# A change to a kernel

A Trainium2 kernel in raw Bass. Each change is traced through the code before it is run; then its result is given, and at the end why.

## The inputs

From the reference program:

~~~python
D_MODEL = 1024
BATCH = 1
SEQ = 256
DEPTH = 2
EPS = 1e-6
HG_HEADS = 4
HG_HEAD_DIM = 128
HG_DIM = HG_HEADS * HG_HEAD_DIM
GLA_HEADS = 4
GLA_DK = 64
GLA_DV = 128
GLA_KDIM = GLA_HEADS * GLA_DK
GLA_VDIM = GLA_HEADS * GLA_DV
GLA_RANK = 16
GLA_TAU = 16.0
LA_CHUNK = 64
NSA_HEADS = 8
NSA_KV_GROUPS = 2
NSA_REP = NSA_HEADS // NSA_KV_GROUPS
NSA_DH = 64
NSA_DIM = NSA_HEADS * NSA_DH
NSA_KV_DIM = NSA_KV_GROUPS * NSA_DH
CMP_STRIDE = 16
CMP_BLK = 2 * CMP_STRIDE
CMP_HID = 128
SLC_BLK = 64
N_SEL = 16
WIN = 512
Q_BLOCK = 128
ROPE_THETA = 500000.0
ROT_DIM = NSA_DH // 4
N_BRANCH = 3
FF_DIM = ((8 * D_MODEL // 3 + 255) // 256) * 256
IN_SPLITS = (HG_DIM, HG_DIM, HG_DIM, HG_DIM,
             GLA_KDIM, GLA_KDIM, GLA_VDIM, GLA_RANK, GLA_VDIM,
             NSA_DIM, NSA_KV_DIM, NSA_KV_DIM, NSA_KV_DIM, NSA_KV_DIM, NSA_KV_DIM, NSA_KV_DIM,
             3 * NSA_HEADS,
             N_BRANCH * D_MODEL)
IN_COLS = sum(IN_SPLITS)
CHUNK = 64
N_ODD = DEPTH // 2
def setup_inputs(seed=0):
    out = dict(first_inputs(seed))
    for name, value in second_inputs(seed + 1).items():
        if name != "x":
            out[name + "_2"] = value
    return out
def setup_inputs(seed=0):
    import zlib
    import numpy as np
    out = dict(_drawn_inputs(seed))
    spreads = {}
    factors = {'hg_lb': 2.908,
     'hg_norm_g': 4.204,
     'gla_norm_g': 3.474,
     'cmp_pos_k': 22.271,
     'pool_scale_2': 3.583,
     'rel_bias_2': 4.864,
     'ssm_conv_b_2': 5.849,
     'ssm_D_2': 3.702,
     'ssm_norm_w_2': 3.419,
     'moe_b_group_2': 17.644,
     'moe_b_expert_2': 22.626,
     'cmp_pos_v': 2.886,
     'norm2_g': 3.132}
    for name, (base, spread) in spreads.items():
        noise = np.random.default_rng([zlib.crc32(name.encode()), seed]).standard_normal(out[name].shape)
        drawn = base * np.exp(spread * noise) if base else spread * noise
        out[name] = __import__('jax').numpy.asarray(drawn.astype(out[name].dtype))
    for name, factor in factors.items():
        out[name] = (out[name] * factor).astype(out[name].dtype)
    return out
~~~

## The kernel

This version passes the check below. Parts that the changes do not touch are left out, as marked.

~~~python
from contextlib import ExitStack
import numpy as np
import concourse.bass as bass
from concourse import mybir
ALU = mybir.AluOpType
ACT = mybir.ActivationFunctionType
F32 = mybir.dt.float32
U32 = mybir.dt.uint32
AX_X = mybir.AxisListType.X
P = 128
T = 256
TT = T // P
D = 1024
KD = D // P
# ... lines 15 to 18 left out
BLOCKS = 8
UNIT = BLOCKS * P
RING = 4
BANK = 512
HG_H, HG_D = 4, 128
GLA_H, GLA_DK, GLA_DV, GLA_RANK = 4, 64, 128, 16
GLA_TAU = 16.0
NSA_H, NSA_G, NSA_DH = 8, 2, 64
CMP_STRIDE, CMP_BLK, CMP_HID = 16, 32, 128
NCMP = T // CMP_STRIDE - 1
ROT = NSA_DH // 4
THETA = 500000.0
N_BR = 3
FF = 2816
KF = FF // P
LEVELS = 7
CHUNK = 64
POOL_WINDOWS = (2, 4, 8, 16)
ATT_H, ATT_DH = 8, 64
REL = 256
SSM_IN = 2048
KS = SSM_IN // P
SSM_H, SSM_P, SSM_G, SSM_N, SSM_CONV = 32, 64, 8, 128, 4
KX = (SSM_IN + 2 * SSM_G * SSM_N) // P
E_G, E_PER = 4, 8
E_N = E_G * E_PER
RT = E_G + E_N
def columns(spec):
    at, out = 0, {}
# ... lines 48 to 51 left out
CONST, N_CONST = columns([
# ... lines 53 to 66 left out
IN_AT = {}
# ... lines 68 to 74 left out
UNITS1 = [("hf", 4), ("hq", 4), ("hi", 4), ("hog", 4), ("gq", 2), ("gk", 2), ("gv", 4), ("misc", 1), ("gog", 4),
          ("nkc", 2), ("nvc", 2), ("nks", 2), ("nkw", 2), ("nq", 4), ("nvsw", 2), ("w1k", 2), ("w1v", 2),
# ... lines 77 to 83 stand in the diff
    k, n = w.shape
    return w.reshape(k // P, P, n // P, P).transpose(2, 0, 1, 3).reshape(-1, P, P)
# ... lines 86 to 91 stand in the diff
    return np.broadcast_to(v.reshape(1, -1), (P, v.size))
def pack(spec, total, parts, dtype=np.float32):
    out = np.zeros((P, total), dtype)
    for name, a in parts.items():
        at, n = spec[name]
# ... lines 97 to 100 left out
def stream_hybrid(w_in, w1k, w1v, br_hg, br_gla, br_nsa, w_out, wg, wu, wd):
    def cols(name):
        at, n = IN_AT[name]
        return w_in[:, at:at + n]
    def twice(name):
        w = cols(name).reshape(D, NSA_G, 1, NSA_DH)
        return np.concatenate([w, w], axis=2).reshape(D, 2 * P)
    feature = lambda w: units_of(weight_blocks(w))
    misc = np.zeros((D, P), w_in.dtype)
# ... lines 110 to 112 left out
    mgate, mix = feature(cols("mgate")), []
    for b, w in enumerate((br_hg, br_gla, br_nsa)):
# ... lines 115 to 124 stand in the diff
    for name, n in UNITS1:
# ... lines 126 to 137 stand in the diff
    s_, t_ = i[:, None], i[None, :]
    upper = (s_ <= t_).astype(np.float32)
    ones = np.ones((P, P), np.float32)
    zeros = np.zeros((P, P), np.float32)
    rot = np.zeros((P, P), np.float32)
    half = ROT // 2
    for base in (0, NSA_DH):
# ... lines 145 to 152 left out
    for base in (0, NSA_DH):
# ... lines 154 to 158 left out
    count = np.stack([w / np.minimum(np.arange(16) + 1, w) for w in POOL_WINDOWS]).astype(np.float32)
# ... lines 160 to 175 left out
        self.sem, self.n, self.base = sem, 0, 0
# ... lines 177 to 181 left out
        self.eng, self.count = eng, count
# ... lines 183 to 187 left out
        self.dram, self.raw, self.high, self.low, self.raw_full = dram, raw, high, low, raw_full
        self.unit_done, self.high_done, self.split = unit_done, high_done, split
        self.place, self.loads, self.base, self.limit = 0, [0] * RING, 0, None
    def load(self, sp, index, slot):
        src = self.dram[index, :, :] if isinstance(index, int) else \
            self.dram[bass.ds(index, 1), :, :].rearrange("o p n -> p (o n)")
        sp.dma_start(self.raw[:, slot, :], src).then_inc(self.raw_full[slot], 16)
    def round_high(self, act, slot):
        return act.copy(self.high[:, slot, :], self.raw[:, slot, :])
    def take_low(self, dve, slot):
        return dve.tensor_tensor(self.low[:, slot, :], self.raw[:, slot, :], self.high[:, slot, :].bitcast(F32),
                                 ALU.subtract)
    def claim(self, n):
        return Units(self, n)
class Units:
    def __init__(self, ring, n):
        self.ring, self.first, self.n = ring, ring.place, n
        self.done0, self.split0, self.high0 = ring.unit_done.n, ring.split.n, ring.high_done.n
# ... lines 206 to 210 left out
        self.more = [ring.limit is None or self.first + i + RING < ring.limit for i in range(n)]
# ... lines 212 to 214 left out
        ring.split.n += n
        ring.high_done.n += n
# ... lines 217 to 224 stand in the diff
            s = (self.first + i) % RING
            act.wait_ge(*self.done(i))
            act.wait_ge(self.ring.raw_full[s], 16 * self.turn[i])
            self.ring.round_high(act, s).then_inc(self.ring.high_done.sem, 1)
    def vector(self, dve, i):
        if self.more[i]:
            dve.wait_ge(self.ring.high_done.sem, self.high0 + i + 1)
            self.ring.take_low(dve, (self.first + i) % RING).then_inc(self.ring.split.sem, 1)
    def sync(self, sp, which=None):
        for i in range(self.n) if which is None else which:
            if self.load_more[i]:
                sp.wait_ge(self.ring.split.sem, self.split0 + i + 1)
                self.ring.load(sp, self.ring.base + (self.first + i + 2 * RING), (self.first + i) % RING)
def three_products(pe, out, stationary, moving, start, stop, **more):
    (sh, sl), (mh, ml) = stationary, moving
    pe.matmul(out, sh, mh, start=start, stop=False, **more)
    pe.matmul(out, sl, mh, start=False, stop=False, **more)
    return pe.matmul(out, sh, ml, start=False, stop=stop, **more)
class Product:
    def __init__(self, units, block0, tiles, kt, banks, token_major=False):
        self.units, self.block0, self.kt, self.banks, self.token_major = units, block0, kt, banks, token_major
# ... lines 246 to 255 left out
    def units_of(self, j):
        lo = self.block0 + 2 * j * self.kt
        hi = lo + self.pairs[j][3] * self.kt
        return range(lo // BLOCKS, hi // BLOCKS)
# ... lines 260 to 268 left out
    def tensor(self, pe, x, j):
        b, before, done, tiles = self.pairs[j]
        if before:
            pe.wait_ge(self.banks.read[b], before)
        blk = self.block0 + 2 * j * self.kt
# ... lines 274 to 288 stand in the diff
                    high, low = self.units.arrived(pe, blk // BLOCKS)
                at = blk % BLOCKS * P
                ins = three_products(pe, self.banks.ps[:, b, m * T:(m + 1) * T], (high[:, at:at + P], low[:, at:at + P]),
                                     (xh[:, k, :], xl[:, k, :]), k == 0, k == self.kt - 1)
                if blk % BLOCKS == BLOCKS - 1:
                    ins.then_inc(self.units.ring.unit_done.sem, 1)
                elif m == tiles - 1 and k == self.kt - 1:
                    ins.then_inc(self.banks.done.sem, 1)
# ... lines 297 to 299 left out
        self.ps, self.read, self.done, self.n = ps, read, done, n
# ... lines 301 to 306 left out
def hybrid_and_moe(nc, stream, const_in, par1_in, lb_in, par2_in, ada_in, c_in, bias_in, x_in, out):
    with ExitStack() as everywhere:
# ... lines 309 to 314 left out
        def sb(name, shape, scope=everywhere, dt=F32):
            return scope.enter_context(nc.sbuf_tensor(name, shape, dt))
        ps = everywhere.enter_context(nc.psum_tensor("ps", [P, 8, BANK], F32))
        raw = sb("raw", [P, RING, UNIT])
        high = sb("high", [P, RING, UNIT], dt=F32R)
        low = sb("low", [P, RING, UNIT], dt=F32R)
        const = sb("const", [P, N_CONST])
        par1 = sb("par1", [P, N_PAR1])
# ... lines 323 to 328 left out
        sq = sb("sq", [P, KD, T])
        stat = sb("stat", [P, 4, T])
        small = sb("small", [P, 2, 8])
# ... lines 332 to 340 left out
        ident, ones = C("ident"), C("ones")
        ring = Ring(stream, raw, high, low, [sem(f"raw_full{i}") for i in range(RING)], signal("unit_done"),
                    signal("high_done"), signal("unit_split"))
        banks = Banks(ps, [sem(f"bank_read{i}") for i in range(4)], signal("bank_done"), 4)
# ... lines 345 to 347 left out
        dve_step, act_step, pool_step = signal("dve_step"), signal("act_step"), signal("pool_step")
        squares, summed, variance, deviation = (signal(n) for n in ("squares", "summed", "variance", "deviation"))
        to_pe, to_pe2, to_act, to_act2, to_dve, to_dve2, to_pool = (
            signal(n) for n in ("for_tensor", "for_tensor2", "for_scalar", "for_scalar2", "for_vector",
                                "for_vector2", "for_gpsimd"))
# ... lines 353 to 358 left out
        def tell(ins, count):
            return ins.then_inc(count.sem, count.one())
# ... lines 361 to 376 left out
                def _(sp):
                    for s in range(RING):
                        sp.wait_ge(ring.raw_full[s], 16 * (ring.loads[s] + 1))
            with new_block() as block:
                @block.sync
                def _(sp):
                    for s in range(RING):
                        sp.sem_clear(ring.raw_full[s])
            with new_block() as block:
                @block.sync
                def _(sp):
                    for s in range(RING):
                        sp.sem_inc(ring.raw_full[s], 16)
                    sp.sem_inc(ring.high_done.sem, RING)
                    sp.sem_inc(ring.split.sem, RING)
# ... lines 392 to 411 left out
            def _(dve):
                for s in range(RING):
                    dve.wait_ge(ring.high_done.sem, s + 1)
                    ring.take_low(dve, s).then_inc(ring.split.sem, 1)
        ring.loads = [1] * RING
        ring.high_done.n = ring.split.n = RING
# ... lines 418 to 459 left out
        def residual_product(n_units, kt, x, gate=None, mods=None):
# ... lines 461 to 467 left out
                def _(sp):
                    for i in range(n_units):
                        if mods is not None:
                            mods.sync(sp, IN_SWIGLU + i)
                        w.sync(sp, [i])
                @block.tensor
                def _(pe):
                    for j in range(KD // 2):
                        prod.tensor(pe, x, j)
                @block.scalar
                def _(act):
                    for i in range(n_units):
                        w.scalar(act, i)
# ... lines 481 to 506 left out
        branches = ExitStack()
        hf = sb("hf", [P, HG_H, T], branches)
        hq = sb("hq", [P, HG_H, T], branches)
        hk = sb("hk", [P, HG_H, T], branches)
        hv = sb("hv", [P, TT, 512], branches)
        hog = sb("hog", [P, 4, T], branches)
        gq = sb("gq", [P, 2, T], branches)
        gk = sb("gk", [P, 2, T], branches)
# ... lines 515 to 521 stand in the diff
        vc = sb("vc", [P, 2, T], branches)
        vsw = sb("vsw", [P, TT, 2 * P], branches)
        yh = sb("yh", [P, 3, 4, T], branches, F32R)
        yl = sb("yl", [P, 3, 4, T], branches, F32R)
        W = sb("W", [P, 3, 4 * T], branches)
        scores = sb("scores", [P, 8, P], branches)
        cross = sb("cross", [P, 4, P], branches)
        with new_block() as block:
            @block.sync
            def _(sp):
                sp.dma_start(lb[:, :], lb_in).then_inc(loaded, 16)
                sp.wait_ge(loaded, 16 * 4)
# ... lines 534 to 549 left out
            def _(act):
                act.wait_ge(to_act.sem, to_act.base + 1)
                act.activation(lbw[:, 3, :], lbw[:, 1, :], ACT.Exp)
                tell(act.activation(lbw[:, 4, :], lbw[:, 2, :], ACT.Exp), to_dve)
                act.wait_ge(to_act.sem, to_act.base + 2)
                tell(act.activation(lbw[:, 0, :], lbw[:, 5, :], ACT.Ln), to_dve)
        class Projections:
            def __init__(self):
# ... lines 558 to 564 stand in the diff
            def take(self, n):
                self.mine = range(self.mine.stop, self.mine.stop + n)
                return self.mine
            def units(self, p):
# ... lines 569 to 572 left out
            def tensor(self, pe, p):
                _, prod, j = self.pairs[p]
                prod.tensor(pe, h, j)
            def scalar(self, act, p):
# ... lines 577 to 580 left out
                if name in ("hq", "hog", "gog"):
                    dst = {"hq": hq, "hog": hog, "gog": gog}[name]
                    acc = prod.wait(act, j)
                    act.activation(dst[:, 2 * j:2 * j + 2, :], acc.rearrange("p (m t) -> p m t", m=2), ACT.Silu) \
                        .then_inc(prod.read(j), 1)
                self.w.scalar(act, units[-1])
            def vector(self, dve, p):
                name, prod, j = self.pairs[p]
                units = self.units(p)
                for i in units[:-1]:
                    self.w.vector(dve, i)
                if name not in ("hq", "hog", "gog"):
# ... lines 593 to 600 stand in the diff
                        dst = {"hi": hv, "gv": gv, "nvsw": vsw}[name]
                        ins = dve.tensor_copy(dst[:, :, j * 2 * P:(j + 1) * 2 * P], acc3)
# ... lines 603 to 606 left out
                    ins.then_inc(prod.read(j), 1)
# ... lines 608 to 612 left out
                def _(sp):
                    proj.sync(sp)
                @block.tensor
                def _(pe):
                    for p in mine:
                        proj.tensor(pe, p)
                @block.scalar
                def _(act):
                    for p in mine:
                        proj.scalar(act, p)
                @block.vector
                def _(dve):
                    for p in mine:
                        proj.vector(dve, p)
# ... lines 627 to 635 left out
        def prepare_hgrn(layer, proj, n):
# ... lines 637 to 639 left out
            with new_block() as block:
                @block.sync
                def _(sp):
                    proj.sync(sp)
                @block.tensor
                def _(pe):
                    for p in mine:
                        proj.tensor(pe, p)
# ... lines 648 to 670 left out
                def _(act):
                    log_sigmoid_tail(act, dist, (to_act.sem, to_act.base + 1), to_dve)
                    proj.scalar(act, mine[0])
                    act.wait_ge(to_act.sem, to_act.base + 2)
                    act.activation(flat(hk[:, :, :]), flat(hk[:, :, :]), ACT.Exp)
                    log_sigmoid_tail(act, dist, (to_act.sem, to_act.base + 3), to_dve)
                    for p in mine[1:]:
                        proj.scalar(act, p)
        def prepare_gla(proj, n):
            mine = proj.take(n)
            with new_block() as block:
                @block.sync
                def _(sp):
                    proj.sync(sp)
# ... lines 685 to 695 stand in the diff
                    tell(ins, to_dve)
                @block.vector
# ... lines 698 to 704 stand in the diff
                    for m in range(2):
# ... lines 706 to 714 left out
                def _(act):
                    for p in mine:
                        proj.scalar(act, p)
                    log_sigmoid_tail(act, W[:, 2, 0:2 * T], (to_act.sem, to_act.base + 1), to_dve2)
# ... lines 719 to 737 left out
                def _(sp):
                    proj.sync(sp)
# ... lines 740 to 747 left out
                    def halves(a, lv):
                        m = 1 << lv
                        v4 = a.rearrange("p (n two m) -> p n two m", two=2, m=m)
                        return v4[:, :, 0, :], v4[:, :, 1, :]
# ... lines 752 to 875 left out
        def attention(block, items, q_of, k_of, add_of, weight_of, small, prob, turned, values, act_after,
# ... lines 877 to 932 left out
            def _(act):
                def exponentials(i):
                    s = small[:, i % 2, :]
                    act.wait_ge(to_act.sem, to_act.base + i + 1)
# ... lines 937 to 948 left out
        cstat = sb("cstat", [P, 4, 16], branches)
# ... lines 950 to 957 stand in the diff
                def _(pe):
                    for j in range(5):
                        if j == 4:
                            pe.wait_ge(to_pe.sem, to_pe.base + 1)
# ... lines 962 to 964 left out
                def _(dve):
                    done = InOrder(dve, dve_step)
                    cos, sin = (C(n).unsqueeze(1).broadcast_to([P, 2, T]) for n in ("cos", "sin"))
                    for j in range(5):
# ... lines 969 to 973 left out
                        if j == 0:
                            tell(ins, to_pe)
# ... lines 976 to 986 stand in the diff
                    w.sync(sp)
# ... lines 988 to 1008 stand in the diff
                    for i in range(4):
                        dve.tensor_copy(vcm[32 * i:32 * i + NCMP, :], ps[32 * i:32 * i + NCMP, 7, 0:NSA_G * NSA_DH])
                @block.tensor
                def _(pe):
# ... lines 1013 to 1032 stand in the diff
                        for g in range(NSA_G):
                            ins = pe.matmul(ps[32 * i:32 * i + NCMP, 7, g * NSA_DH:(g + 1) * NSA_DH],
                                            hid[:, 1, g * NCMP:(g + 1) * NCMP], P1("w2_v"), start=True, stop=True,
                                            tile_position=(0, 32 * i))
# ... lines 1037 to 1055 stand in the diff
            lo = h % 2 * NSA_DH
            return buf[lo:lo + NSA_DH, h // 2, t * P:(t + 1) * P]
# ... lines 1058 to 1106 left out
                def _(act):
                    act.wait_ge(to_act.sem, to_act.base + 1)
                    tell(act.activation(W[:, 1, 0:BANK], W[:, 1, 0:BANK], ACT.Exp, scale=NSA_DH ** -0.5), to_dve)
# ... lines 1110 to 1157 left out
                def _(sp):
                    w.sync(sp)
# ... lines 1160 to 1197 left out
                def _(act):
                    for c in range(KD // 2):
                        tell(act.copy(hh[:, 2 * c:2 * c + 2, :], x[:, 2 * c:2 * c + 2, :]), to_dve)
                @block.vector
                def _(dve):
                    for c in range(KD // 2):
                        low_half(dve, c, x)
# ... lines 1205 to 1207 left out
        ADA = 6 * KD
# ... lines 1209 to 1250 left out
                def _(sp):
                    for i in range(w.n):
                        mods.sync(sp, min(i // 4 * 3 + min(i % 4, 2), IN_SWIGLU))
                        w.sync(sp, [i])
                @block.tensor
                def _(pe):
                    for j in range(KF):
                        prod.tensor(pe, h, j)
# ... lines 1259 to 1289 left out
                def _(sp):
                    w.sync(sp)
# ... lines 1292 to 1298 left out
                def _(act):
                    for i in range(w.n):
                        w.scalar(act, i)
                @block.vector
                def _(dve):
                    for i in range(w.n):
                        w.vector(dve, i)
# ... lines 1306 to 1311 left out
                def _(act):
                    act.dma_start(par1[:, :], par1_in[bass.ds(layer, 1), :, :].rearrange("o p n -> p (o n)")) \
                        .then_inc(par_loaded, 16)
                    act.wait_ge(par_loaded, 16)
# ... lines 1316 to 1343 left out
        ring.place, ring.base, ring.limit = 0, DEPTH * N_U1, N_U2
# ... lines 1345 to 1372 left out
            bias = sb("bias", [P, ATT_H, 3 * P], pa)
# ... lines 1374 to 1379 left out
                def _(sp):
                    w.sync(sp)
                @block.tensor
                def _(pe):
                    for prod in prods:
                        for j in range(2):
                            prod.tensor(pe, h, j)
# ... lines 1387 to 1422 left out
                        done(dve.tensor_tensor(mean[:, 0, d, 0:16], win[:, 0:16], C("count", 16 * d, 16), ALU.mult))
# ... lines 1424 to 1435 left out
                def _(act):
                    for d in range(4):
                        act.wait_ge(to_act.sem, to_act.base + d + 1)
                        tell(act.copy(cath[:, d, :], mean[:, 0, d, :]), to_dve)
# ... lines 1440 to 1539 left out
        hidden_done, silu_done, column_ready, product_step, weighed, hidden_high = (
            signal(n) for n in ("hidden_done", "silu_done", "combine_columns_ready", "silu_times_up",
                                "hidden_weighed", "hidden_high"))
# ... lines 1543 to 1556 stand in the diff
                return not isinstance(i, int) or first + i * per + k + ahead * RING < ring.limit
            with new_block() as block:
                @block.sync
                def _(sp):
                    def turn(i):
# ... lines 1562 to 1582 stand in the diff
                                pe.wait_ge(column_ready.sem, i + (col0 + 2))
                            for t in range(TT):
# ... lines 1585 to 1676 stand in the diff
            inner = mb.enter_context(ExitStack())
# ... lines 1678 to 1692 left out
                def _(sp):
                    w.sync(sp)
                @block.tensor
                def _(pe):
                    for j in range(24):
                        prod.tensor(pe, h, j)
# ... lines 1699 to 1751 left out
                def _(act):
                    log_sigmoid_tail(act, soft[:, :], (to_act.sem, to_act.base + 1), to_dve2)
                    tell(act.activation(acs[:, 0, :], P2("a_log"), ACT.Exp), to_dve2)
# ... lines 1755 to 1863 left out
                def _(act):
                    for h in range(SSM_H):
                        act.wait_ge(seg_ready.sem, seg_ready.base + h + 1)
                        tell(act.activation(seg[:, h % 4, :], seg[:, h % 4, :], ACT.Exp), exp_done)
# ... lines 1868 to 1904 left out
                def _(act):
                    for c in range(4):
                        tell(act.copy(zh[:, 4 * c:4 * c + 4, :], z[:, 4 * c:4 * c + 4, :]), to_dve)
# ... lines 1908 to 1929 left out
            def _(sp):
                sp.dma_start(out, xT[:, :, :]).then_inc(stored, 16)
                sp.wait_ge(stored, 16)
def kernel(x, norm1_g, w_in, hg_lb, hg_norm_g, gla_w2, gla_b, gla_norm_g, cmp_pos_k, cmp_pos_v,
# ... lines 1934 to 1940 left out
    A = np.asarray
    fc = lambda v: feature_columns(A(v))
    units = []
    for l in range(DEPTH):
        units += stream_hybrid(*(A(w[l]) for w in (w_in, cmp_w1_k, cmp_w1_v, w_br_hg, w_br_gla, w_br_nsa, w_out,
                                                   w_ffn_gate, w_ffn_up, w_ffn_down)))
# ... lines 1947 to 1953 stand in the diff
    def pos(v):
        return A(v).reshape(-1, 2, NSA_DH).transpose(1, 2, 0).reshape(P, -1)
    par1 = np.stack([pack(PAR1, N_PAR1, {
# ... lines 1957 to 1987 left out
~~~

## The check

Each version is built for the chip and then run in the instruction-level simulator with its race detector on. The run must end, and the outputs must be finite and agree with the reference within bounds. A version can fail by a data race, a semaphore race, a deadlock, NaN or inf, wrong values, a read of memory that it has not written, or a refusal by the build. The simulator fills memory that was never written with NaN and refuses most reads of bytes that still belong to an earlier tile.

## Change 1, to the kernel above

~~~diff
--- before.py
+++ after.py
@@ -77,7 +77,7 @@
           ("mix", 36), ("w_out", 8), ("ffn_gu", 44), ("ffn_d", 22), ("filler", 3)]
 N_U1 = sum(n for _, n in UNITS1)
 assert N_U1 % RING == 0
-UNITS2 = [("mix_in", 16), ("mix_out", 8), ("moe0", 96), ("ssm_in", 48), ("ssm_out", 16), ("moe1", 96)]
+UNITS2 = [("mix_in", 16), ("mix_out", 8), ("moe0", 97), ("ssm_in", 48), ("ssm_out", 16), ("moe1", 97)]
 N_U2 = sum(n for _, n in UNITS2)
 N_UNITS = DEPTH * N_U1 + N_U2
 def weight_blocks(w):
@@ -86,6 +86,9 @@
 def units_of(blocks):
     n = len(blocks) // BLOCKS
     return blocks.reshape(n, BLOCKS, P, P).transpose(0, 2, 1, 3).reshape(n, P, UNIT)
+def token_major_units(w):
+    k, n = w.shape
+    return w.reshape(-1, 4, P, n // (2 * P), 2 * P).transpose(3, 0, 2, 1, 4).reshape(-1, P, UNIT)
 def feature_columns(v):
     return v.reshape(-1, P).T
 def rows(v):
@@ -115,10 +118,11 @@
         branch = feature(w)
         for j in range(KD // 2):
             mix += [mgate[8 * b + 2 * j:8 * b + 2 * j + 2], branch[j:j + 1]]
-    parts = {n: feature(cols(n)) for n in ("hf", "hq", "hi", "gq", "gk", "gv", "nq", "hog", "gog")}
+    parts = {n: feature(cols(n)) for n in ("hf", "hq", "gq", "gk", "nq", "hog", "gog")}
     parts.update({n: feature(twice(n)) for n in ("nkc", "nvc", "nks", "nkw")})
     parts.update({
-        "misc": feature(misc), "nvsw": feature(np.concatenate([cols("nvs"), cols("nvw")], axis=1)),
+        "hi": token_major_units(cols("hi")), "gv": token_major_units(cols("gv")),
+        "misc": feature(misc), "nvsw": token_major_units(np.concatenate([cols("nvs"), cols("nvw")], axis=1)),
         "w1k": units_of(w1k.reshape(-1, P, CMP_HID)), "w1v": units_of(w1v.reshape(-1, P, CMP_HID)),
         "mix": np.concatenate(mix), "w_out": feature(w_out), "ffn_gu": feature(gu), "ffn_d": feature(wd),
         "filler": np.zeros((3, P, UNIT), w_in.dtype)})
@@ -126,12 +130,11 @@
         assert len(parts[name]) == n, (name, len(parts[name]))
     return [parts[name] for name, n in UNITS1]
 def moe_units(w1, w3, w2):
-    out = []
-    for e in range(0, E_N, 2):
-        for i in (e, e + 1):
-            out += [units_of(weight_blocks(w1[i])), units_of(weight_blocks(w3[i]))]
-        out += [w2[e:e + 2]]
-    return np.concatenate(out)
+    before, out = np.zeros((1, P, UNIT), w2.dtype), []
+    for e in range(E_N):
+        out += [units_of(weight_blocks(w1[e])), units_of(weight_blocks(w3[e])), before]
+        before = w2[e:e + 1]
+    return np.concatenate(out + [before])
 def constants():
     i = np.arange(P)
     t = np.arange(T)
@@ -217,8 +220,10 @@
     def done(self, i):
         return self.ring.unit_done.sem, self.done0 + i + 1
     def arrived(self, pe, i):
+        pe.wait_ge(self.ring.split.sem, self.split0 - RING + i + 1)
+        return self.halves(i)
+    def halves(self, i):
         s = (self.first + i) % RING
-        pe.wait_ge(self.ring.split.sem, self.split0 - RING + i + 1)
         return self.ring.high[:, s, :], self.ring.low[:, s, :]
     def scalar(self, act, i):
         if self.more[i]:
@@ -274,15 +279,16 @@
         xh, xl = x
         for m in range(tiles):
             if self.token_major:
-                high, low = self.units.arrived(pe, blk // BLOCKS)
-                for t in range(TT):
-                    for k in range(self.kt):
-                        w = (a[:, k * P:(k + 1) * P] for a in (high, low))
-                        ins = three_products(pe, self.banks.ps[:, b, t * T + m * P:t * T + (m + 1) * P],
-                                             (xh[:, k, t * P:(t + 1) * P], xl[:, k, t * P:(t + 1) * P]), tuple(w),
-                                             k == 0, k == self.kt - 1)
-                ins.then_inc(self.units.ring.unit_done.sem, 1)
-                blk += self.kt
+                for k in range(self.kt):
+                    i = blk // BLOCKS + k // 4
+                    if m == 0 and k % 4 == 0:
+                        self.units.arrived(pe, i)
+                    at = k % 4 * 2 * P
+                    ins = three_products(pe, self.banks.ps[:, b, m * T:(m + 1) * T],
+                                         (xh[:, k, m * P:(m + 1) * P], xl[:, k, m * P:(m + 1) * P]),
+                                         [a[:, at:at + 2 * P] for a in self.units.halves(i)], k == 0, k == self.kt - 1)
+                    if m == 1 and k % 4 == 3:
+                        ins.then_inc(self.units.ring.unit_done.sem, 1)
                 continue
             for k in range(self.kt):
                 if blk % BLOCKS == 0 or (m == 0 and k == 0):
@@ -515,7 +521,6 @@
         gg = sb("gg", [P, 2, T], branches)
         gv = sb("gv", [P, TT, 512], branches)
         glr = sb("glr", [P, T], branches)
-        gl_tok = sb("gl_tok", [P, TT, GLA_RANK], branches)
         gates = sb("gates", [P, TT, 24], branches)
         gog = sb("gog", [P, 4, T], branches)
         qk = sb("qk", [P, 10, T], branches)
@@ -558,7 +563,7 @@
                 self.w = ring.claim(sum(n for _, n in UNITS1[:15]))
                 self.pairs, at = [], 0
                 for name, n in UNITS1[:15]:
-                    prod = Product(self.w, at * BLOCKS, n, KD, banks, name in ("hi", "misc", "gv", "nvsw"))
+                    prod = Product(self.w, at * BLOCKS, n, KD, banks, name in ("hi", "gv", "nvsw"))
                     self.pairs += [(name, prod, j) for j in range((n + 1) // 2)]
                     at += n
                 self.mine = range(0)
@@ -593,8 +598,8 @@
                     acc = prod.wait(dve, j)
                     acc3 = acc.rearrange("p (m t) -> p m t", m=2)
                     if name == "misc":
-                        dve.tensor_copy(gl_tok[:, :, :], acc3[:, :, 0:GLA_RANK])
-                        ins = dve.tensor_copy(gates[:, :, :], acc3[:, :, 32:32 + 24])
+                        dve.tensor_copy(glr[0:GLA_RANK, :], acc[0:GLA_RANK, 0:T])
+                        ins = dve.tensor_copy(glr[32:32 + 24, :], acc[32:32 + 24, 0:T])
                     elif name == "gq":
                         ins = dve.tensor_scalar(gq[:, :, :], acc3, GLA_DK ** -0.5, None, ALU.mult)
                     elif name in ("hi", "gv", "nvsw"):
@@ -685,11 +690,11 @@
                 @block.tensor
                 def _(pe):
                     for t in range(TT):
-                        ins = pe.transpose(ps[0:GLA_RANK, 4, t * P:(t + 1) * P], gl_tok[:, t, :], ident)
+                        ins = pe.transpose(ps[:, 4, t * 32:t * 32 + 24], glr[32:32 + 24, t * P:(t + 1) * P],
+                                           ident[32:32 + 24, 32:32 + 24])
                     tell(ins, to_dve)
                     for p in mine:
                         proj.tensor(pe, p)
-                    pe.wait_ge(to_pe.sem, to_pe.base + 1)
                     for m in range(2):
                         ins = pe.matmul(ps[:, 5, m * T:(m + 1) * T], P1("gla_w2")[0:GLA_RANK, m * P:(m + 1) * P],
                                         glr[0:GLA_RANK, :], start=True, stop=True)
@@ -698,7 +703,7 @@
                 def _(dve):
                     done = InOrder(dve, dve_step)
                     dve.wait_ge(to_dve.sem, to_dve.base + 1)
-                    tell(dve.tensor_copy(glr[0:GLA_RANK, :], ps[0:GLA_RANK, 4, 0:T]), to_pe)
+                    dve.tensor_copy(gates[:, :, :], ps[:, 4, 0:2 * 32].rearrange("p (t n) -> p t n", t=TT)[:, :, 0:24])
                     for p in mine:
                         proj.vector(dve, p)
                     dve.wait_ge(to_dve.sem, to_dve.base + 2)
@@ -950,8 +955,7 @@
         kcd = sb("kcd", [P, 2 * NCMP], branches)
         vcm = sb("vcm", [P, NSA_G * NSA_DH], branches)
         hid = sb("hid", [P, 2, 2 * NCMP], branches)
-        posh = sb("posh", [P, 32], branches, F32R)
-        posl = sb("posl", [P, 32], branches, F32R)
+        both = sb("window_halves", [P, 2, 16, 2 * (2 * NCMP + 2)], branches, F32R)
         def rope():
             with new_block() as block:
                 @block.tensor
@@ -976,11 +980,9 @@
                         done(dve.tensor_tensor(x, x, cos, ALU.mult))
                         done(dve.tensor_tensor(x, x, turned, ALU.add))
         def compress(w):
-            kd = [W[:, 0, i * 2 * T:(i + 1) * 2 * T].rearrange("p (g t) -> p g t", g=2) for i in range(2)]
-            kh, kl = ([a[:, 2, 2 * i:2 * i + 2, :] for i in range(2)] for a in (yh, yl))
+            cols = 2 * NCMP + 2
+            win = [W[:, i, 0:16 * cols].rearrange("p (j c) -> p j c", c=cols) for i in range(2)]
             at, _ = PAR1["pos_k"]
-            pos = par1[:, at:at + 32]
-            rows_ = ((slice(0, NSA_DH), T), (slice(NSA_DH, P), T - 1))
             with new_block() as block:
                 @block.sync
                 def _(sp):
@@ -988,21 +990,28 @@
                 @block.vector
                 def _(dve):
                     for i, src in enumerate((qk[:, 4:6, :], vc[:, :, :])):
-                        dve.tensor_copy(kd[i][0:NSA_DH, :, :], src[0:NSA_DH, :, :])
-                        ins = dve.tensor_copy(kd[i][NSA_DH:P, :, 0:T - 1], src[NSA_DH:P, :, 1:T])
-                        tell(ins, to_act)
+                        for half in range(2):
+                            r = slice(half * NSA_DH, (half + 1) * NSA_DH)
+                            for g in range(NSA_G):
+                                first = src[r, g, 0:T].rearrange("p (n j two) -> p two j n", j=8, two=2)[:, half, :, :]
+                                c = slice(g * NCMP, (g + 1) * NCMP)
+                                dve.tensor_copy(win[i][r, 0:8, c], first[:, :, 0:NCMP])
+                                dve.tensor_copy(win[i][r, 8:16, c], first[:, :, 1:NCMP + 1])
+                        pos = par1[:, at + 16 * i:at + 16 * (i + 1)]
+                        tell(dve.tensor_copy(win[i][:, :, 2 * NCMP:cols], pos.unsqueeze(2).broadcast_to([P, 16, 2])),
+                             to_act)
                     for i in range(2):
                         dve.wait_ge(to_dve.sem, to_dve.base + i + 1)
-                        if i == 0:
-                            dve.tensor_tensor(posl[:, :], pos, posh[:, :].bitcast(F32), ALU.subtract)
-                        for r, n in rows_:
-                            ins = dve.tensor_tensor(kl[i][r, :, 0:n], kd[i][r, :, 0:n], kh[i][r, :, 0:n].bitcast(F32),
-                                                    ALU.subtract)
-                        tell(ins, to_pe)
+                        tell(dve.tensor_tensor(both[:, i, :, cols:2 * cols], win[i],
+                                               both[:, i, :, 0:cols].bitcast(F32), ALU.subtract), to_pe)
                     for i in range(2):
                         w.vector(dve, 2 * i)
                         dve.wait_ge(*w.done(2 * i + 1))
-                        tell(dve.tensor_copy(cstat[:, 0, i:i + 1], ps[:, 4 + i, 64:65]), to_act)
+                        done = InOrder(dve, dve_step)
+                        s = W[:, 2, 64 * i:64 * i + cols]
+                        done(dve.tensor_copy(s, ps[:, 4 + i, cols:2 * cols]))
+                        done(dve.tensor_tensor(s, s, ps[:, 4 + i, 0:cols], ALU.add))
+                        tell(dve.tensor_copy(cstat[:, 0, i:i + 1], s[:, cols - 1:cols]), to_act)
                         w.vector(dve, 2 * i + 1)
                     dve.wait_ge(to_dve.sem, to_dve.base + 3)
                     dve.tensor_copy(kcd[:, :], ps[:, 6, 0:2 * NCMP])
@@ -1013,20 +1022,15 @@
                     for i in range(2):
                         pe.wait_ge(to_pe.sem, to_pe.base + i + 1)
                         halves = [w.arrived(pe, 2 * i + u) for u in range(2)]
-                        for what in range(2):
-                            for j in range(2 * BLOCKS):
-                                if what:
-                                    x = [a[:, 16 * i + j:16 * i + j + 1].broadcast_to([P, 2]) for a in (posh, posl)]
-                                    o = ps[:, 4 + i, 64:66]
-                                else:
-                                    x = [a[i][:, :, 2 * j:2 * j + CMP_STRIDE * (NCMP - 1) + 1:CMP_STRIDE]
-                                         .rearrange("p g n -> p n g") for a in (kh, kl)]
-                                    o = ps[:, 4 + i, 0:2 * NCMP].rearrange("p (n g) -> p n g", g=2)
-                                at = j % BLOCKS * P
-                                ins = three_products(pe, o, [a[:, at:at + P] for a in halves[j // BLOCKS]], x, j == 0,
-                                                     j == 2 * BLOCKS - 1)
-                                if what and j % BLOCKS == BLOCKS - 1:
-                                    ins.then_inc(ring.unit_done.sem, 1)
+                        for j in range(2 * BLOCKS):
+                            at = j % BLOCKS * P
+                            wh, wl = (a[:, at:at + P] for a in halves[j // BLOCKS])
+                            pe.matmul(ps[:, 4 + i, 0:2 * cols], wh, both[:, i, j, :], start=(j == 0), stop=False,
+                                      skip_group_check=True)
+                            ins = pe.matmul(ps[:, 4 + i, 0:cols], wl, both[:, i, j, 0:cols], start=False,
+                                            stop=(j == 2 * BLOCKS - 1), skip_group_check=True)
+                            if j % BLOCKS == BLOCKS - 1:
+                                ins.then_inc(ring.unit_done.sem, 1)
                     pe.wait_ge(to_pe2.sem, to_pe2.base + 2)
                     pe.matmul(ps[:, 6, 0:2 * NCMP], P1("w2_k"), hid[:, 0, :], start=True, stop=True)
                     for i in range(4):
@@ -1037,19 +1041,14 @@
                     tell(ins, to_dve)
                 @block.scalar
                 def _(act):
-                    act.copy(posh[:, :], pos)
                     for i in range(2):
                         act.wait_ge(to_act.sem, to_act.base + i + 1)
-                        for r, n in rows_:
-                            ins = act.copy(kh[i][r, :, 0:n], kd[i][r, :, 0:n])
-                        tell(ins, to_dve)
+                        tell(act.copy(both[:, i, :, 0:cols], win[i]), to_dve)
                     for i in range(2):
                         w.scalar(act, 2 * i)
                         act.wait_ge(to_act.sem, to_act.base + i + 3)
-                        ins = act.activation(hid[:, i, :].rearrange("p (g n) -> p g n", g=2),
-                                             ps[:, 4 + i, 0:2 * NCMP].rearrange("p (n g) -> p g n", g=2), ACT.Gelu_apprx_tanh,
-                                             bias=cstat[:, 0, i:i + 1])
-                        tell(ins, to_pe2)
+                        tell(act.activation(hid[:, i, :], W[:, 2, 64 * i:64 * i + 2 * NCMP], ACT.Gelu_apprx_tanh,
+                                            bias=cstat[:, 0, i:i + 1]), to_pe2)
                         w.scalar(act, 2 * i + 1)
                     act.activation(flat(gates[:, :, :]), flat(gates[:, :, :]), ACT.Sigmoid)
         def query_half(h, buf, t):
@@ -1543,14 +1542,12 @@
         hidh = sb("hidden_high_half", [P, 2, T], adaln, F32R)
         hidl = sb("hidden_low_half", [P, 2, T], adaln, F32R)
         def experts(l, last):
-            assert ring.place % RING == 0
             turns, per, per_slot = E_N // 4, 12, 12 // RING
             first, loads = ring.place, list(ring.loads)
             unit0, high0, split0 = ring.unit_done.n, ring.high_done.n, ring.split.n
             hid0, silu0, col0, prod0 = hidden_done.n, silu_done.n, column_ready.n, product_step.n
             weighed0, hhigh0 = weighed.n, hidden_high.n
-            up_unit = [6 * (j // 2) + 2 * (j % 2) for j in range(4)]
-            down_unit = [6 * (j // 2) + 4 + j % 2 for j in range(4)]
+            slot = lambda k: (first + k) % RING
             hidden = [sq[:, j, :] for j in range(2)]
             looped = turns - 1 if last else turns
             def more(i, k, ahead):
@@ -1562,21 +1559,33 @@
                         for k in range(per):
                             if more(i, k, 2):
                                 sp.wait_ge(ring.split.sem, i * per + (split0 + k + 1))
-                                ring.load(sp, i * per + (ring.base + first + k + 2 * RING), k % RING)
+                                ring.load(sp, i * per + (ring.base + first + k + 2 * RING), slot(k))
                     with sp.Fori(0, looped) as i:
                         turn(i)
                     if last:
                         turn(looped)
+                    else:
+                        sp.wait_ge(ring.split.sem, split0 + turns * per + 1)
+                        ring.load(sp, ring.base + first + turns * per + 2 * RING, slot(0))
                 @block.tensor
                 def _(pe):
                     pe.wait_ge(column_ready.sem, col0 + 1)
                     for b in range(4):
                         pe.matmul(ps[:, 4 + b, :], ones, flat(sq[:, 4:6, :]), start=True, stop=True,
                                   skip_group_check=True)
+                    def halves(i, k):
+                        pe.wait_ge(ring.split.sem, i * per + (split0 - RING + k + 1))
+                        return high[:, slot(k), :], low[:, slot(k), :]
+                    def down(i, j):
+                        pe.wait_ge(hidden_done.sem, i * 4 + (hid0 + 1 + j + 1))
+                        w = halves(i, 3 * j + 2 if j < 4 else per)
+                        for m in range(KD):
+                            ins = three_products(pe, ps[:, 4 + m // 2, m % 2 * T:(m % 2 + 1) * T],
+                                                 [a[:, m * P:(m + 1) * P] for a in w],
+                                                 (hidh[:, (j + 1) % 2, :], hidl[:, (j + 1) % 2, :]), False, False,
+                                                 skip_group_check=True)
+                        ins.then_inc(ring.unit_done.sem, 1)
                     with pe.Fori(0, turns) as i:
-                        def halves(k):
-                            pe.wait_ge(ring.split.sem, i * per + (split0 - RING + k + 1))
-                            return high[:, k % RING, :], low[:, k % RING, :]
                         def up(j):
                             pe.wait_ge(hidden_done.sem, i * 4 + (hid0 + j + 1))
                             if j == 0:
@@ -1585,92 +1594,85 @@
                                 pe.matmul(ps[:, 2 + j % 2, t * P:(t + 1) * P],
                                           ccol[:, t, j:j + 1].broadcast_to([P, P]), ident, start=True, stop=True)
                             for m in range(2):
-                                w = halves(up_unit[j] + m)
+                                w = halves(i, 3 * j + m)
                                 for k in range(KD):
                                     ins = three_products(pe, ps[:, j % 2, m * T:(m + 1) * T],
                                                          [a[:, k * P:(k + 1) * P] for a in w], (hh[:, k, :], hl[:, k, :]),
                                                          k == 0, k == KD - 1)
                                 ins.then_inc(ring.unit_done.sem, 1)
-                        def down(j):
-                            w = halves(down_unit[j])
-                            pe.wait_ge(hidden_done.sem, i * 4 + (hid0 + 2 + j + 1))
-                            for m in range(KD):
-                                ins = three_products(pe, ps[:, 4 + m // 2, m % 2 * T:(m % 2 + 1) * T],
-                                                     [a[:, m * P:(m + 1) * P] for a in w],
-                                                     (hidh[:, j % 2, :], hidl[:, j % 2, :]), False, False,
-                                                     skip_group_check=True)
-                            ins.then_inc(ring.unit_done.sem, 1)
-                        for j in (0, 2):
+                        for j in range(4):
                             up(j)
-                            up(j + 1)
-                            down(j)
-                            down(j + 1)
-                @block.scalar
-                def _(act):
+                            down(i, j)
+                    down(turns - 1, 4)
+                @block.scalar
+                def _(act):
+                    def next_high(i, k):
+                        if more(i, k, 1):
+                            s = slot(k)
+                            act.wait_ge(ring.unit_done.sem, i * per + (unit0 + k + 1))
+                            act.wait_ge(ring.raw_full[s], i * (16 * per_slot) + 16 * (loads[s] + k // RING + 1))
+                            ring.round_high(act, s).then_inc(ring.high_done.sem, 1)
                     def turn(i):
-                        def next_high(k):
-                            if more(i, k, 1):
-                                s = k % RING
-                                act.wait_ge(ring.unit_done.sem, i * per + (unit0 + k + 1))
-                                act.wait_ge(ring.raw_full[s], i * (16 * per_slot) + 16 * (loads[s] + k // RING + 1))
-                                ring.round_high(act, s).then_inc(ring.high_done.sem, 1)
                         for j in range(4):
-                            k = up_unit[j]
-                            next_high(k)
+                            k = 3 * j
+                            next_high(i, k)
                             act.wait_ge(ring.unit_done.sem, i * per + (unit0 + k + 2))
                             act.wait_ge(hidden_done.sem, i * 4 + (hid0 + j + 1))
                             act.activation(hidden[j % 2], ps[:, j % 2, 0:T], ACT.Silu).then_inc(silu_done.sem, 1)
-                            next_high(k + 1)
+                            next_high(i, k + 1)
                             act.wait_ge(weighed.sem, i * 4 + (weighed0 + j + 1))
-                            act.wait_ge(ring.unit_done.sem, i * per + (unit0 + down_unit[j] - 5))
+                            act.wait_ge(ring.unit_done.sem, i * per + (unit0 + k))
                             act.copy(hidh[:, j % 2, :], hidden[j % 2]).then_inc(hidden_high.sem, 1)
-                            if j % 2:
-                                next_high(down_unit[j] - 1)
-                                next_high(down_unit[j])
+                            next_high(i, k + 2)
                     with act.Fori(0, looped) as i:
                         turn(i)
                     if last:
                         turn(looped)
+                    else:
+                        next_high(turns - 1, per)
                 @block.vector
                 def _(dve):
                     dve.memset(sq[:, 4:6, :], 0.0).then_inc(column_ready.sem, 1)
                     dve.memset(small[:, 0, 0:1], 0.0).then_inc(hidden_done.sem, 1)
-                    dve.memset(small[:, 0, 1:2], 0.0).then_inc(hidden_done.sem, 1)
+                    for half in (hidh, hidl):
+                        ins = dve.tensor_copy(half[:, 1, :], sq[:, 4, :])
+                    ins.then_inc(hidden_done.sem, 1)
+                    def next_low(i, k):
+                        if more(i, k, 1):
+                            dve.wait_ge(ring.high_done.sem, i * per + (high0 + k + 1))
+                            ring.take_low(dve, slot(k)).then_inc(ring.split.sem, 1)
                     def turn(i):
-                        def next_low(k):
-                            if more(i, k, 1):
-                                dve.wait_ge(ring.high_done.sem, i * per + (high0 + k + 1))
-                                ring.take_low(dve, k % RING).then_inc(ring.split.sem, 1)
                         dve.tensor_copy(ccol[:, :, :], combine[:, :, bass.ds(i * 4, 4)]).then_inc(column_ready.sem, 1)
                         for j in range(4):
-                            next_low(up_unit[j])
+                            next_low(i, 3 * j)
                             dve.wait_ge(silu_done.sem, i * 4 + (silu0 + j + 1))
                             dve.tensor_tensor(hidden[j % 2], hidden[j % 2], ps[:, j % 2, T:2 * T], ALU.mult) \
                                 .then_inc(product_step.sem, 1)
                             dve.wait_ge(product_step.sem, i * 4 + (prod0 + j + 1))
                             dve.tensor_tensor(hidden[j % 2], hidden[j % 2], ps[:, 2 + j % 2, 0:T], ALU.mult) \
                                 .then_inc(weighed.sem, 1)
-                            next_low(up_unit[j] + 1)
+                            next_low(i, 3 * j + 1)
                             dve.wait_ge(hidden_high.sem, i * 4 + (hhigh0 + j + 1))
                             dve.tensor_tensor(hidl[:, j % 2, :], hidden[j % 2], hidh[:, j % 2, :].bitcast(F32),
                                               ALU.subtract).then_inc(hidden_done.sem, 1)
-                            if j % 2:
-                                next_low(down_unit[j] - 1)
-                                next_low(down_unit[j])
+                            next_low(i, 3 * j + 2)
                     with dve.Fori(0, looped) as i:
                         turn(i)
                     if last:
                         turn(looped)
-                    dve.wait_ge(ring.unit_done.sem, unit0 + turns * per)
+                    else:
+                        next_low(turns - 1, per)
+                    dve.wait_ge(ring.unit_done.sem, unit0 + turns * per + 1)
                     for m in range(KD):
                         dve.scalar_tensor_tensor(xT[:, m, :], ps[:, 4 + m // 2, m % 2 * T:(m % 2 + 1) * T],
                                                  gate(l, 1)[:, m:m + 1], xT[:, m, :], ALU.mult, ALU.add)
-            for count, n in ((ring.unit_done, turns * per), (ring.split, turns * per), (ring.high_done, turns * per),
+            for count, n in ((ring.unit_done, turns * per + 1), (ring.split, turns * per + 1),
+                             (ring.high_done, turns * per + 1),
                              (hidden_done, 2 + E_N), (silu_done, E_N), (column_ready, 1 + turns),
                              (product_step, E_N), (weighed, E_N), (hidden_high, E_N)):
                 count.n += n
-            ring.place += turns * per
-            ring.loads = [n + turns * per_slot for n in loads]
+            ring.place += turns * per + 1
+            ring.loads = [n + turns * per_slot + (s == slot(0)) for s, n in enumerate(loads)]
         def mamba():
             mb = ExitStack()
             z = sb("z", [P, KS, T], mb)
@@ -1947,7 +1949,7 @@
     feature = lambda w: units_of(weight_blocks(A(w)))
     mix = A(mix_w_in_2[0])
     ssm = A(ssm_w_in_2[0])
-    units += [feature(mix), feature(mix_w_out_2[0]), moe_units(A(moe_w1_2[0]), A(moe_w3_2[0]), A(moe_w2_2[0])),
+    units += [feature(mix[:, :1536]), token_major_units(mix[:, 1536:]), feature(mix_w_out_2[0]), moe_units(A(moe_w1_2[0]), A(moe_w3_2[0]), A(moe_w2_2[0])),
               feature(ssm[:, :SSM_IN + KX * P]), feature(ssm_w_out_2[0]),
               moe_units(A(moe_w1_2[1]), A(moe_w3_2[1]), A(moe_w2_2[1]))]
     stream = np.concatenate(units)
~~~

### Trace

1. The hunks, in order.
- UNITS2: `moe0` and `moe1` go from 96 to 97 units.
- `token_major_units` is new. It packs `hi`, `gv`, `nvsw` and the last 512 mix columns. `moe_units` now delays each w2 unit by one expert behind a zero unit.
- `Units.arrived` is split in two, with `halves` carrying no wait.
- `Product.tensor`: the token-major branch has weights moving 256 columns wide.
- `gl_tok` is removed. `misc` becomes feature-major into `glr` rows 0:16 and 32:56. `prepare_gla` transposes the gates through bank 4.
- `compress`: `both` replaces `posh`/`posl`, with windows in W[:,0:2], sums in W[:,2], and banks 4 and 5.
- `experts`: slots are offset by `first`, `down` lags one expert, one tail unit is added, and `hidh`/`hidl` get an initial fill.

2. Does the new packing match its reader? `w.reshape(-1,4,P,n/256,256)` transposed (3,0,2,1,4) gives, for each column pair, two units of four k tiles by 256 columns. The reader uses `i = blk // BLOCKS + k // 4` and `at = k % 4 * 2 * P`. For k=0, 3, 4, 7 this gives units 0, 0, 1, 1 at 0, 768, 0, 768. The output `m*T:(m+1)*T` is token tile m by 256 columns, and `acc3` copied to `dst[:, :, j*2P:(j+1)*2P]` agrees.

3. Could holding two units stall the ring? The units are released at m=1, k=3 and k=7. Both come from refills made before these releases, since the ring holds four. `arrived` ran at m=0 for each unit, so the m=1 read through `halves` is covered by that earlier wait on the same queue.

4. Misc: feature order puts column c on partition c, and the old slices 0:16 and 32:56 become rows. `blk % BLOCKS == BLOCKS - 1` increments `unit_done` once, as the token-major branch did. The body of `prod.wait` is left out. The transpose takes a [24,128] input at partition 32 with `ident[32:56,32:56]`, so K=24 and both operands start at 32, a legal row group. The output is [128,24] at columns 0 and 32 of bank 4. The removed `to_pe` wait guarded a `glr` write that no longer happens in that block; rows 0:16 now come from the earlier misc block. The gates copy waits for `to_dve.base + 1`.

5. Compress: `cols` is 32, so each window view fills 512 of 1024 floats. For half 0, j=3, n=2, the source token is 16*2+6=38, and the old index was 2*3+16*2=38. Half 1 gives 39, as the old shifted copy did. Rows 8..15 use n+1. `pos` takes 16 columns per tensor. Products: wh times all 64 columns, then wl times columns 0:32. The sum of the two column halves is the three-product value. The group starts at j=0 over all 64 columns, and the second matmul adds on written bits.

6. Compress ordering: DVE tells `to_act` after the windows, the scalar engine writes the high half, DVE waits for `to_dve` and subtracts, and PE waits for `to_pe`. The sum steps `s` pass through `done(...)`. The scalar engine waits for base+3 and base+4, which the `cstat` copies supply. `hid` is still g-major, matching `hid[:, 1, g * NCMP:...]`. `both` takes 8192 bytes per partition against 384 freed. Too many allocations are left out to form the total.

7. Experts, counts. Let e = 4i+j. Up units are 3e and 3e+1, and unit 3e+2 is down(e-1). `hidden_done` holds 2 plus finished experts.
- up(e) waits for e+1, meaning e-2 is finished and its bank is free.
- down(i,j) waits for e+2, meaning e-1 is finished. It reads half (j+1)%2, the parity of e-1.
- The tail waits for 28+6=34=2+32.
- The scalar copy into `hidh[j%2]` waits for `unit_done` 3e, which is after down(e-2). This closes the overwrite question for e=0, 1, 5 and 31.

8. Is there a cycle? up(e+1) needs units 3e+3 and 3e+4, whose refills are indices 3e-1 and 3e. down(e) at unit 3e+5 needs index 3e+1, taken before expert e's `hidden_done`. Index 3e+2 is released by down(e-1), which needs only expert e-1. No cycle appears. The tail unit 96 needs split index 92, produced in turn 7 at k=8. In the last call `first`=185 and limit=282, so k=8 gives 185+84+8+4=281<282 and k=9 stops. The loop's loads reach 185+72+11+8=276. `loads` adds one for `slot(0)`. The non-last branches all handle index 96.

9. Experts, initial fill. Unit 2 of the first turn multiplies `hidh[:,1]`, so it must be finite. The lines are:
`dve.memset(sq[:, 4:6, :], 0.0).then_inc(column_ready.sem, 1)`
`dve.memset(small[:, 0, 0:1], 0.0).then_inc(hidden_done.sem, 1)`
`ins = dve.tensor_copy(half[:, 1, :], sq[:, 4, :])`.
The copy reads bytes that the first memset writes on the same engine. Does any wait order them? DVE waits on neither `column_ready` nor anything else before the copies. Only PE waits for `col0 + 1`. The Trainium skill's VectorE page says the pipeline drain does not make a same-engine read-after-write safe and a semaphore is needed. It also reports that one intervening op removed the stale read in measurement, and `memset(small…)` is such an op, but that is an observation and no semaphore edge. The kernel orders this kind of dependence elsewhere: `product_step` exists only so DVE can wait between two of its own multiplications on `hidden[j % 2]`, and `InOrder` does it in `compress`. The removed code had no DVE read of `sq[:, 4]` here. The question stays open against the change.

10. Neighbours: PE reads the filled halves only after `hidden_done` 2, carried by the second copy. The first copy completes before it on the in-order queue. The `ccol` rewrite follows `hidden_done` of the prior turn's last expert, so PE has finished with it.

11. Weighing: the packing, counters, ring offset and lagged buffers close. The unordered read of `sq[:, 4, :]` after its memset is present on every schedule, and a race detector going by semaphore edges would report it at the first `experts` call. Secondary risks are the unseen SBUF total and the offset-32 transpose. The forecast is a data race on `sq`; what could save it is a detector that accepts queue order on this engine.

Verdict before the run: it fails with a data race (chance of passing: 35 in 100).

### Result

The version failed with a data race.

~~~text
RaceCondition: Single-core race (core 0)
READ(sq) without proper synchronization with prior op WRITE(sq) which is DVE instruction #1551, but this READ is only synchronized with DVE instructions through #1550.
Prior Instruction I-11161 : DVE Memset out=[dt.float32@sq_set+1024:[[2048, 128], [1, 512]]] mode=Const constant=0  update:S[combine_columns_ready]++1
Current Instruction I-11163 : DVE TensorCopy out=[dt.float32r@hidden_high_half_set+256:[[512, 128], [1, 256]]] in=[dt.float32@sq_set+1024:[[2048, 128], [1, 256]]] 
~~~

## Trying a fix

Step 9 of the trace found this fault. I-11161 is the memset of `sq[:, 4:6, :]` that increments `combine_columns_ready`; I-11163 is the first copy of `sq[:, 4, :]`, into `hidh[:, 1, :]`. Vector needs its own wait for `col0 + 1` before both copies.

~~~diff
--- before.py
+++ after.py
@@ -1635,4 +1635,5 @@
                     dve.memset(sq[:, 4:6, :], 0.0).then_inc(column_ready.sem, 1)
                     dve.memset(small[:, 0, 0:1], 0.0).then_inc(hidden_done.sem, 1)
+                    dve.wait_ge(column_ready.sem, col0 + 1)
                     for half in (hidh, hidl):
                         ins = dve.tensor_copy(half[:, 1, :], sq[:, 4, :])
~~~

The new wait counts exactly the increment carried by the memset, so both copies start after the zeros have landed. It cannot block, since that memset precedes it on the same queue, and every later `column_ready` increment comes after the wait. No count or allocation changes. The risk is a second fault hidden behind this stop: the lagged expert loop, the tail unit and the final values have not been checked yet. Chance of passing: 80 in 100.

The patched version passed the check.

The run confirms that the wait closes the race on `sq` and that the simulator then reports nothing else, in the lagged loop, the tail unit or the values; the patched version was not run on a chip. The patch cures the fault and keeps the whole change. The wait could equally stand before the memset of `small`, which needs no zeros from `sq`.

## Why change 1 failed

A read of bytes that the same engine has just written needs an explicit drain or a wait that covers the write's completion: on the write's own increment, on that of a later compute instruction of that engine, or on an increment that another engine makes after its own wait for the write. The message counts it so, with "synchronized with DVE instructions through #1550", and the Trainium skill's VectorE page agrees: the drain is no fence. Before the change DVE copied nothing out of `sq[:, 4:6, :]` here; only PE read the zeros, behind its own wait.

A chip would probably be unharmed (not run): that page measured that one intervening DVE op removes the stale read. The copied half also meets only the all-zero unit `before` of `moe_units`, so any finite stale value still contributes zero.

The trace in hindsight. The forecast of a data race on `sq` was right, and step 9 decided it. The counts of steps 7 and 8 hold on a recount: 97 units in each `experts` call, a last `first` of 185 against a limit of 282, a tail wait of 28+6=34, and 281 as the last refill's index. So do the 8192 bytes for `both` against 384 freed in step 6.

The doubts about the SBUF total and the transpose at partition 32 are carried unchanged by the patched version, so the build and the simulator accept both. That leaves the chip unsettled. The body of `prod.wait`, which step 4 noted as left out, raised no fault either. The closing doubt, a detector that accepts queue order on this engine, is refuted by the message.

To carry over. When a change adds a read of a buffer to an engine that has just written it, check that this same engine drains in between or waits for the write, through its increment or that of a later compute instruction of the engine. Another engine's wait on that semaphore orders the pair only if the reading engine then waits for that engine in turn, and an unrelated instruction in between does not order it for the checker.
